# A change to a kernel

A Trainium2 kernel in Tile. Each change is traced through the code before it is run; then its result is given, and at the end why.

## The inputs

From the reference program:

~~~python
D_MODEL = 1024
BATCH = 1
SEQ = 1024
DEPTH = 1
CTX_LEN = 256
GRID_W = 64
HEAD_DIM = 64
BRANCH_WIDTH = 512
N_BRANCH = 3
A_HEADS = 8
A_KV_HEADS = 2
WINDOW = 128
B_HEADS = 8
B_KV_HEADS = 2
C_HEADS = 4
C_DK = 128
C_DV = 128
CHUNK = 64
BLOCK = 128
D_FF = 2816
CONV_W = 3
ROPE_THETA = 10000.0
AXIS_ROPE_DIM = HEAD_DIM // 2
N_MOD = 6
EPS = 1e-6
NEG_BIG = -1e30
PROJ_SIZES = (A_HEADS * HEAD_DIM, A_KV_HEADS * HEAD_DIM, A_KV_HEADS * HEAD_DIM,
              B_HEADS * HEAD_DIM, B_KV_HEADS * HEAD_DIM, B_KV_HEADS * HEAD_DIM,
              C_HEADS * C_DK, C_HEADS * C_DK, C_HEADS * C_DK, C_HEADS * C_DV, C_HEADS * C_DV,
              N_BRANCH * D_MODEL)
PROJ_WIDTH = sum(PROJ_SIZES)
kernel_name = 'hybrid_gated_swa_axial_hgrn2_dit'
_drawn_inputs = setup_inputs
def setup_inputs(seed: int = 0) -> dict:
    key = jax.random.key(seed)
    ks = jax.random.split(key, 22)
    nrm = lambda k, shape, s: jax.random.normal(k, shape, jnp.float32) * s
    L = DEPTH
    return {
        'x': nrm(ks[0], (BATCH, SEQ, D_MODEL), 1.0),
        'c': nrm(ks[1], (BATCH, D_MODEL), 1.0),
        'ctx': nrm(ks[2], (BATCH, CTX_LEN, D_MODEL), 1.0),
        'c_ctx': nrm(ks[3], (D_MODEL,), 1.0),
        'w_mod': nrm(ks[4], (L, D_MODEL, N_MOD * D_MODEL), 0.5 * D_MODEL ** -0.5),
        'b_mod': nrm(ks[5], (L, N_MOD * D_MODEL), 0.02),
        'norm_mix': 1.0 + nrm(ks[6], (L, D_MODEL), 0.05),
        'norm_ffn': 1.0 + nrm(ks[7], (L, D_MODEL), 0.05),
        'w_in': nrm(ks[8], (L, D_MODEL, PROJ_WIDTH), D_MODEL ** -0.5),
        'sink_a': nrm(ks[9], (L, A_HEADS), 0.5),
        'qn_b': 1.0 + nrm(ks[10], (L, HEAD_DIM), 0.05),
        'kn_b': 1.0 + nrm(ks[11], (L, HEAD_DIM), 0.05),
        'lb_fwd': nrm(ks[12], (L, C_HEADS * C_DK), 1.0),
        'lb_bwd': nrm(ks[13], (L, C_HEADS * C_DK), 1.0),
        'gn_c': 1.0 + nrm(ks[14], (L, C_DV), 0.05),
        'w_branch': nrm(ks[15], (L, N_BRANCH, BRANCH_WIDTH, D_MODEL), BRANCH_WIDTH ** -0.5),
        'w_out': nrm(ks[16], (L, D_MODEL, D_MODEL), D_MODEL ** -0.5),
        'w_up': nrm(ks[17], (L, D_MODEL, 2 * D_FF), D_MODEL ** -0.5),
        'w_dw': nrm(ks[18], (L, CONV_W, 2 * D_FF), CONV_W ** -0.5),
        'b_dw': nrm(ks[19], (L, 2 * D_FF), 0.02),
        'w_down': nrm(ks[20], (L, D_FF, D_MODEL), D_FF ** -0.5),
        'norm_final': 1.0 + nrm(ks[21], (D_MODEL,), 0.05),
    }
def setup_inputs(seed=0):
    import zlib
    import numpy as np
    out = dict(_drawn_inputs(seed))
    spreads = {}
    factors = {'ctx': 4.834,
     'b_mod': 2.888,
     'norm_mix': 6.753,
     'norm_ffn': 3.6,
     'sink_a': 8.0,
     'qn_b': 8.0,
     'kn_b': 8.0,
     'gn_c': 8.0,
     'b_dw': 22.115}
    for name, (base, spread) in spreads.items():
        noise = np.random.default_rng([zlib.crc32(name.encode()), seed]).standard_normal(out[name].shape)
        drawn = base * np.exp(spread * noise) if base else spread * noise
        out[name] = jnp.asarray(drawn.astype(out[name].dtype))
    for name, factor in factors.items():
        out[name] = (out[name] * factor).astype(out[name].dtype)
    return out
~~~

## The kernel

This version passes the check below. Parts that the changes do not touch are left out, as marked.

~~~python
import math
from contextlib import ExitStack
import numpy as np
import concourse.bass as bass
import concourse.tile as tile
from concourse import mybir
F32 = mybir.dt.float32
F32R = mybir.dt.float32r
U32 = mybir.dt.uint32
AF = mybir.ActivationFunctionType
ALU = mybir.AluOpType
AX = mybir.AxisListType
# ... lines 13 to 17 left out
L = 1024
LT = L // P
# ... lines 20 to 29 left out
GATES_A = 7
# ... lines 31 to 67 left out
def build(tc, ins, out):
    nc = tc.nc
    V, A, G, T, SP = nc.vector, nc.scalar, nc.gpsimd, nc.tensor, nc.sync
    with ExitStack() as top:
# ... lines 72 to 81 left out
        def cs(shape, name, dt=F32):
# ... lines 83 to 85 left out
        def mm2(name):
            return ps.tile([P, 2, 512], F32, tag="mm", name=name)
        def bank(tag, name, shape=(P, 4, P), dt=F32):
            return ps.tile(list(shape), dt, tag=tag, name=name)
        ones = cs([P, KT * 2], "ones")
        V.memset(ones, 1.0)
        mhalf = cs([P, 8], "mhalf")
        V.memset(mhalf, -0.5)
        cc = cs([P, KT, 2], "cc")
        lbr = cs([P, 8], "lbr")
        SP.dma_start(lbr, ins["lb"])
        SP.dma_start(cc, ins["cc"])
        tmpv = cs([P, KT, 2], "tmpv")
        scc = cs([P, KT, 2], "scc")
        gains = cs([P, 3, KT], "gains")
        SP.dma_start(gains, ins["gains"])
        bmod = cs([P, 48], "bmod")
# ... lines 103 to 105 left out
        gnc = cs([P, 1], "gnc")
        identr = ct([P, P], "identr", F32R)
        G.tensor_copy(identr, ident)
        mods = cs([P, 4, KT], "mods")
        af = cs([P, KT], "a_ffn")
        m01 = cs([P, KT, 2, 2], "m01")
        a01 = cs([P, KT, 2], "a01")
        lbs = cs([P, 3, 8], "lbs")
# ... lines 114 to 197 left out
        def rms_pow(r):
            V.tensor_scalar(out=r, in0=r, scalar1=1.0 / D, scalar2=EPS, op0=ALU.mult, op1=ALU.add)
            G.tensor_tensor(out=r, in0=r, in1=mhalf[:, :r.shape[1]], op=ALU.pow)
# ... lines 201 to 214 left out
        with ExitStack() as s0:
# ... lines 216 to 248 left out
            A.activation(tmpv, cc, AF.Sigmoid)
# ... lines 250 to 266 left out
            def turn(i):
                row = rows.pop(i)
# ... lines 269 to 396 left out
            def x_stats():
# ... lines 398 to 402 left out
                G.tensor_tensor(out=rl, in0=rl, in1=mhalf, op=ALU.pow)
# ... lines 404 to 419 left out
            def ctx_kv():
# ... lines 421 to 423 left out
                for br in range(2):
                    ws = [w_raw(ins["w_tm"][(br * 3 + 2) * 2 + kh], 4, 256) for kh in range(2)]
                    for tt in range(2):
                        z = bank("b", f"ckv{br}{tt}", (P, 256))
# ... lines 428 to 430 left out
                        kv = cp.tile([P, 256], F32, tag="ckvs", name=f"ckvs{br}{tt}", bufs=2)
                        if br == 0:
# ... lines 433 to 440 left out
                        SP.dma_start(kv_d[br][tt], kv)
# ... lines 442 to 446 left out
            xin.close()
            early = {("q", 0): proj("q", 0)}
            cp2 = Aligned(s0.enter_context(tc.tile_pool(name="cp2", bufs=1, reuse_waits="tile")))
            Fp = cF
            B = 1
            while B < LC:
                nb = LC // (2 * B)
                Kv = cK.rearrange("p d h (n r b) -> p d h n r b", r=2, b=B)
                Fv = Fp.rearrange("p d h (n r) -> p d h n r", r=2)
                for d in range(2):
                    K_ = Kv[:, d, :, :, d, :]
                    F_ = Fv[:, d, :, :, 1 - d, None].to_broadcast([P, CH, nb, B])
                    V.tensor_tensor(out=K_, in0=K_, in1=F_, op=ALU.mult)
                if 2 * B < LC:
                    Fn = cp2.tile([P, 2, CH, nb], F32, tag=f"cF{B}", name=f"cF{B}")
                    V.tensor_tensor(out=Fn, in0=Fv[:, :, :, :, 0], in1=Fv[:, :, :, :, 1], op=ALU.mult)
                    Fp = Fn
                B *= 2
            for h in range(CH):
                pt = bank("a", f"ckp{h}", (P, 2, 2, P))
                for d in range(2):
                    for c in range(2):
                        T.transpose(pt[:, d, c], cK[:, d, h, c * P:(c + 1) * P], ident)
                kt = cp2.tile([P, 2, 2, P], F32, tag="ckt", name=f"ckt{h}")
                A.copy(kt, pt)
                for d in range(2):
                    u = bank("b", f"cu{h}{d}", (P, P))
                    for c in range(2):
                        T.matmul(u, kt[:, d, c], cV[:, c, h], start=c == 0, stop=c == 1)
                    A.copy(st_ctx[:, h, d], u)
        def gate_unit(pool, n, i, mode, place=None, by=SP, func=None):
            w = w_unit(ins["w_cm"][U_C["gate"] + n * 8 + i], KT, P)
            for hf in range(2):
                if mode == "b":
                    z = bank("b", f"gz{n}{i}{hf}", (P, 512))
                else:
                    if hf == 0:
                        z2 = mm2(f"gz{n}{i}")
                    z = z2[:, hf]
                for k in range(KT):
                    gemm_cm(z, (w[0][:, k:k + 1], w[1][:, k:k + 1]), H, slice(hf * 512, hf * 512 + 512),
                            k0=k, first=k == 0, last=k == KT - 1)
                    if k < KT - 1:
                        yield
                if place is None or isinstance(place, tuple):
                    gs = pool.tile([P, 512], F32, name=f"gs{n}{i}{hf}",
                                   **(dict(tag=place[hf], bufs=1) if place else dict(tag="gs", bufs=2)))
                else:
                    gs = place[:, 0, hf * 512:hf * 512 + 512]
                if func is None:
                    A.copy(gs, z)
                else:
                    A.activation(gs, z, func)
                by.dma_start(gate_d[n, i][:, hf * 512:hf * 512 + 512], gs)
                yield
        def gate_units(pool, units, mode):
            for n, i in units:
                yield from gate_unit(pool, n, i, mode)
        def mod_rest(pool, js, bufs, gap=False):
            for j in js:
                acc = pool.tile([P, D], F32, tag="macc", name=f"macc{j}", bufs=1)
                for k in range(KT):
                    wm = pool.tile([P, D], F32, tag="wmr", name=f"wmr{j}{k}", bufs=bufs)
                    SP.dma_start(wm, ins["w_mod"][k * P:(k + 1) * P, (j + 2) * D:(j + 3) * D])
                    if k == 0:
                        V.tensor_scalar(out=acc, in0=wm, scalar1=scc[:, k, 0:1], scalar2=None, op0=ALU.mult)
                    else:
                        V.scalar_tensor_tensor(out=acc, in0=wm, scalar=scc[:, k, 0:1], in1=acc,
                                               op0=ALU.mult, op1=ALU.add)
                    yield
                if gap:
                    yield
                for hf in range(2):
                    pm2 = bank("a", f"pm2{j}{hf}")
                    for i in range(4):
                        T.transpose(pm2[:, i], acc[:, (hf * 4 + i) * P:(hf * 4 + i + 1) * P], ident)
                    V.reduce_sum(out=mods[:, j, hf * 4:hf * 4 + 4], in_=pm2, axis=AX.X)
                V.tensor_tensor(out=mods[:, j], in0=mods[:, j], in1=bmod[:, (j + 2) * 8:(j + 3) * 8], op=ALU.add)
                if j == 2:
                    V.scalar_tensor_tensor(out=af, in0=mods[:, 2], scalar=1.0, in1=gains[:, 1], op0=ALU.add, op1=ALU.mult)
# ... lines 527 to 533 stand in the diff
            SP.dma_start(masks, ins["hmask"])
            late = []
            for h in range(CH):
                late = hgrn_head(nc, c1, h, proj, early, mm2, bank, ident, masks, lb, oml, st_ctx, gnc, mhalf, y_d, late)
            for j, _ in enumerate(gate_unit(c1, *gates[0], "mm", c1.tile([P, 2, L], F32, tag="F1", name="g0"), G, AF.Sigmoid)):
                if late and j % 6 == 5:
                    late.pop(0)()
        stx.close()
        KQ = KT // 2
        LH = L // 2
        t1, t2 = slice(0, LH), slice(LH, L)
        def split(parts, src):
            A.copy(parts[0], src)
            V.tensor_tensor(out=parts[1], in0=src, in1=parts[0].bitcast(F32), op=ALU.subtract)
        def w_split(src, nk, ncol):
            cnt[0] += 1
            hi, lo = (wp.tile([P, 1024], F32R, tag=t, name=f"{t}{cnt[0]}", bufs=n)[:, :nk * ncol]
                      .rearrange("p (k n) -> p k n", k=nk) for t, n in (("wh", WH), ("wl", WL)))
            split((hi, lo), src)
            return hi, lo
        with ExitStack() as sp3:
            hs_ = Aligned(sp3.enter_context(tc.tile_pool(name="hs_", bufs=1, reuse_waits="tile")))
            p3 = Aligned(sp3.enter_context(tc.tile_pool(name="p3", bufs=2, side="right", reuse_waits="tile")))
            sub, add_ = ALU.subtract, ALU.add
            hb = {(a, b): [p[:, a * KQ:(a + 1) * KQ, (t1, t2)[b]] for p in H] for a in range(2) for b in range(2)}
            ht = {n: [hs_.tile([P, KQ, LH], F32R, tag=f"T{n}{p}", name=f"T{n}{p}") for p in "hl"] for n in (2, 1, 3, 4)}
            p3.tile([P, 512], F32, tag="hsq", name="hsq", bufs=1)
            p3.tile([P, 512], F32, tag="cs", name="cs0", bufs=1)
            p3.tile([P, 1024], F32, tag="s", name="s0", bufs=1)
            def ctile(nm):
                return p3.tile([P, 2, 512], F32, tag="c", name=f"c{nm}", bufs=5)
            def h_sums():
                f = {}
                def whole(a, b, k):
                    if (a, b) == (1, 1) or a == 0 and b * k != 2:
                        f[a, b, k] = ctile(f"h{a}{b}{k}")
                    else:
                        f[a, b, k] = p3.tile([P, 2, 512], F32, name=f"ch{a}{b}{k}", bufs=1,
                                             tag={(1, 2): "t12", (0, 0): "tbk", (0, 2): "tbq"}[b, k])
                    SP.dma_start(f[a, b, k], h_d[a * KQ + k:a * KQ + k + 2, :, (t1, t2)[b]].rearrange("k p t -> p k t"))
                def put(n, out, x, y, k):
                    V.tensor_tensor(out=out, in0=x, in1=y, op=sub)
                    split([p[:, k:k + 2] for p in ht[n]], out)
                for k in range(0, KQ, 2):
                    whole(0, 0, k)
                    whole(0, 1, k)
                    t = f[0, 0, k]
                    put(1, t, f[0, 1, k], t, k)
                for k in range(0, KQ, 2):
                    b, t = f[0, 1, k], f[0, 0, k]
                    whole(1, 1, k)
                    put(2, t, f[1, 1, k], t, k)
                    put(3, b, f[1, 1, k], b, k)
# ... lines 587 to 595 stand in the diff
            tabs = {}
            def table(nm):
                if nm not in tabs:
                    g = qnb if nm == "q" else knb
                    tabs[nm] = p3.tile([P, LT, 2, 2, 32], F32, tag=f"tb{nm}", name=f"tb{nm}", bufs=1)
                    for r in range(2):
                        V.tensor_tensor(out=tabs[nm][:, :, :, r], in0=cs, op=ALU.mult,
                                        in1=g[:, None, None, r * 32:(r + 1) * 32].to_broadcast([P, LT, 2, 32]))
                return tabs[nm]
            S_ORDER = ((0, 0), 1, 2, (1, 1), 3, (1, 0), 4)
            def pair(nm, W, regions, unit, drains, behind):
                def load(t, i, j):
                    ws = W(i, j)
                    n = 256 // len(ws)
                    for x, w in enumerate(ws):
                        SP.dma_start(t[:, :, x * n:(x + 1) * n], w)
                    return t
                def raw(i, j):
                    cnt[0] += 1
                    t = wp.tile([P, 1024], F32, tag="wr", name=f"wr{cnt[0]}", bufs=WR)
                    return load(t.rearrange("p (k n) -> p k n", k=KQ), i, j)
                s = p3.tile([P, 1024], F32, tag="s", name=f"s{nm}", bufs=1).rearrange("p (k n) -> p k n", k=KQ)
                def tt(out, x, y, op=sub):
                    V.tensor_tensor(out=out, in0=x, in1=y, op=op)
                    return out
                for q in range(7):
                    with tc.high_priority(offset=wprio[0] + SPRIO):
                        if q == 0:
                            src = raw(0, 0)
                        elif q == 1:
                            src = tt(load(s, 1, 0), s, raw(1, 1), add_)
                        elif q == 2:
                            src = tt(s, s, raw(0, 0))
                        elif q == 3:
                            r = raw(0, 1)
                            src = tt(r, r, s)
                        elif q == 4:
                            src = tt(s, raw(1, 1), s)
                        else:
                            src = raw(*((0, 1), (1, 1))[q - 5])
                        w = w_split(src, KQ, 256)
                    b = S_ORDER[q]
                    h = hb[b] if isinstance(b, tuple) else ht[b]
                    for x in range(len(regions(q))):
                        unit(regions(q)[x], w, h, x, q in (0, 1, 5))
                        if behind and x % (len(regions(q)) // 2) == 0:
                            behind.pop(0)()
                    drains(q)
            OUT = {0: "11", 1: "22", 2: "12", 3: "12", 4: "22", 5: "11", 6: "21"}
            def gate_group(gs):
                nm = f"g{gs[0][0]}{gs[0][1]}"
                z = [mm2(f"{nm}{x}") for x in range(2)]
                zc = []
                c = {}
                def regions(q):
                    if q == 5:
                        if not zc:
                            zc.extend(bank("ab"[x], f"{nm}c{x}", (P, 512)) for x in range(2))
                        return zc
                    z_ = z[q % 2 if q < 4 else 0]
                    return [z_[:, x] for x in range(2)]
                def unit(z, w, h, x, new):
                    on = dict(skip_group_check=True)
                    cs_ = slice(x * P, (x + 1) * P)
                    for k in range(KQ):
                        T.matmul(z, w[0][:, k, cs_], h[0][:, k], start=new and k == 0, stop=False, **on)
                        T.matmul(z, w[0][:, k, cs_], h[1][:, k], start=False, stop=False, **on)
                        T.matmul(z, w[1][:, k, cs_], h[0][:, k], start=False, stop=k == KQ - 1, **on)
                def drains(q):
                    x = OUT[q]
                    if x not in c:
                        c[x] = ctile(f"{nm}{x}")
                    z_ = z[q % 2 if q < 4 else 0]
                    if q in (0, 1, 2, 6):
                        A.copy(c[x], z_)
                    elif q == 5:
                        for y in range(2):
                            V.tensor_tensor(out=c[x][:, y], in0=zc[y], in1=c[x][:, y], op=add_)
                    else:
                        V.tensor_tensor(out=c[x], in0=z_, in1=c[x], op=add_)
                    if q >= 3:
                        n, i = gs[(int(x[0]) - 1) * 2]
                        SP.dma_start(gate_d[n, i:i + 2, :, (t1, t2)[int(x[1]) - 1]].rearrange("i p t -> p i t"), c[x])
                def W(i, j):
                    return [ins["w_cm"][U_C["gate"] + n * 8 + g].rearrange("p (k n) -> p k n", n=P)[:, j * KQ:(j + 1) * KQ]
                            for n, g in gs[2 * i:2 * i + 2]]
                pair(nm, W, regions, unit, drains, behind)
            def rope(x, nb, nh, tt, tab, nm):
                t12 = p3.tile([P, 2, nb, nh, 64], F32, tag="t12", name=f"t12{nm}", bufs=1)
                ts = slice(tt, tt + nb)
                for w in range(2):
                    if tab is None:
                        V.tensor_tensor(out=t12[:, w].rearrange("p t h (r c) -> p t (h r) c", r=2),
                                        in0=x.rearrange("p t (h c) -> p t h c", c=32),
                                        in1=cs[:, ts, w][:, :, None, :].to_broadcast([P, nb, nh * 2, 32]), op=ALU.mult)
                    else:
                        V.tensor_tensor(out=t12[:, w], in0=x.rearrange("p t (h e) -> p t h e", e=64), op=ALU.mult,
                                        in1=tab[:, ts, w].rearrange("p t r c -> p t (r c)")[:, :, None, :]
                                        .to_broadcast([P, nb, nh, 64]))
                xh = x.rearrange("p t (h e) -> p t h e", e=64)
                V.tensor_tensor(out=xh[:, :, :, 0:32], in0=t12[:, 0, :, :, 0:32], in1=t12[:, 1, :, :, 32:64], op=sub)
                V.tensor_tensor(out=xh[:, :, :, 32:64], in0=t12[:, 0, :, :, 32:64], in1=t12[:, 1, :, :, 0:32], op=add_)
            def finish(br, u, hf, c):
                nh = 4 if u < 2 else 2
                nb = 8 // nh
                def some_tiles(t):
                    nm = f"{br}{u}{hf * 4 + t}"
                    x = c[:, t:t + nb, :nh * 64]
                    if br == 1:
                        sq = p3.tile([P, nb, nh, 64], F32, tag="cs" if u < 2 and t // nb % 2 else "hsq",
                                     name=f"hsq{nm}", bufs=1)
                        A.activation(sq, x.rearrange("p t (h e) -> p t h e", e=64), AF.Square)
                        rs = p3.tile([P, nb, nh], F32, tag="hrs", name=f"hrs{nm}")
                        V.reduce_sum(out=rs, in_=sq, axis=AX.X)
                        V.tensor_scalar(out=rs, in0=rs, scalar1=1.0 / 64, scalar2=EPS, op0=ALU.mult, op1=ALU.add)
                        G.tensor_tensor(out=rs, in0=rs, in1=mhalf.rearrange("p (t h) -> p t h", t=nb), op=ALU.pow)
                        V.tensor_tensor(out=x.rearrange("p t (h e) -> p t h e", e=64),
                                        in0=x.rearrange("p t (h e) -> p t h e", e=64),
                                        in1=rs[:, :, :, None].to_broadcast([P, nb, nh, 64]), op=ALU.mult)
                    rope(x, nb, nh, hf * 4 + t, None if br == 0 else table("q" if u < 2 else "k"), nm)
                def store():
                    if u == 2:
                        SP.dma_start(kv_d[br][2 + hf * 4:6 + hf * 4].rearrange("t p n -> p t n"), c)
                    else:
                        SP.dma_start(q_d[br][hf * 4:hf * 4 + 4, :, u * 256:(u + 1) * 256].rearrange("t p n -> p t n"), c)
                behind.extend([(lambda t=t: some_tiles(t)) for t in range(0, 4, nb)] + [store])
            def tok_pair(a, b):
                nm = f"t{a[0]}{a[1]}"
                za, zb = (mm2(f"tm{nm}{x}").rearrange("p a (t n) -> p (a t) n", n=256) for x in range(2))
                zc = [None, None]
                c = {}
                def regions(q):
                    if q == 5 and zc[0] is None:
                        zc[:] = [bank("ab"[x], f"tm{nm}c{x}", (P, 2, 256)) for x in range(2)]
                    if q == 5:
                        return [zc[t // 2][:, t % 2] for t in range(4)]
                    z = (za, zb)[q % 2 if q < 4 else 0]
                    return [z[:, t] for t in range(4)]
                def unit(z, w, h, t, new):
                    wh, wl = w
                    hh_, hl_ = h
                    ts = slice(t * P, (t + 1) * P)
                    on = dict(skip_group_check=True)
                    for k in range(KQ):
                        T.matmul(z, hh_[:, k, ts], wh[:, k], start=new and k == 0 and t % 2 == 0, stop=False, **on)
                        T.matmul(z, hh_[:, k, ts], wl[:, k], start=False, stop=False, **on)
                        T.matmul(z, hl_[:, k, ts], wh[:, k], start=False, stop=k == KQ - 1, **on)
                def drains(q):
                    x = OUT[q]
                    if x not in c:
                        c[x] = ctile(f"{nm}{x}").rearrange("p a (t n) -> p (a t) n", n=256)
                    if q in (0, 1, 2, 6):
                        A.copy(c[x], (za, zb)[q % 2])
                    elif q == 5:
                        for y in range(2):
                            V.tensor_tensor(out=c[x][:, 2 * y:2 * y + 2], in0=zc[y], in1=c[x][:, 2 * y:2 * y + 2], op=add_)
                    else:
                        V.tensor_tensor(out=c[x], in0=(za, zb)[q % 2], in1=c[x], op=add_)
                    if q >= 3:
                        finish(*(a if x[0] == "1" else b), int(x[1]) - 1, c[x])
                def W(i, j):
                    br, u = (a, b)[i]
                    return [ins["w_tm"][(br * 3 + u) * 2 + j].rearrange("p (k n) -> p k n", n=256)]
                pair(nm, W, regions, unit, drains, behind)
# ... lines 760 to 772 stand in the diff
                gen = gate_units(ap_, units, "b")
                attention(tc, nc, ap_, br, ins, kv_d[br], q_d[br], y_d, mm2, bank, ident, identr, gen, nf)
                for _ in gen:
                    raise RuntimeError("filler left")
        hpool.close()
        f2s = ExitStack()
        f2 = Aligned(f2s.enter_context(tc.tile_pool(name="f2", bufs=1, side="right", reuse_waits="tile")))
        blk = {}
        for nm in ("11", "21", "12", "22"):
            blk[nm] = tuple(f2.tile([P, KQ, LH], F32R, tag=f"B{nm}{p}", name=f"B{nm}{p}") for p in "hl")
        fps = ExitStack()
        fp = Aligned(fps.enter_context(tc.tile_pool(name="fp", bufs=1, side="right", reuse_waits="tile")))
        xm = [fp.tile([P, L], F32, tag=f"xm{k}", name=f"xm{k}") for k in range(KT)]
        def half(i, hf):
            return tuple(t[:, i % KQ] for t in blk["12"[i // KQ] + "12"[hf]])
        with ExitStack() as sm:
            mp = Aligned(sm.enter_context(tc.tile_pool(name="mp", bufs=2, reuse_waits="tile")))
            mq = Aligned(sm.enter_context(tc.tile_pool(name="mq", bufs=1, reuse_waits="tile")))
            merge_up(tc, nc, mp, ins, gate_d, y_d, xm, half, w_unit, gemm_cm, mm2, mod_rest(mq, (0, 1), 1, True))
        pcs = top.enter_context(ExitStack())
        pc = Aligned(pcs.enter_context(tc.tile_pool(name="pc", bufs=1, reuse_waits="tile")))
        cw = pc.tile([P, 2 * FT, 4], F32, tag="cw", name="cw")
        SP.dma_start(cw, ins["conv"])
        ffs = ExitStack()
        ff = Aligned(ffs.enter_context(tc.tile_pool(name="ff", bufs=2, reuse_waits="tile")))
        def sumsq(pool, parts, src, i, name, n, NPOOL, eng=G):
            first = i in (0, NPOOL, KT - 1)
            sq = pool.tile([P, n], F32, tag="ss" if first and i < KT - 1 else "sq", name=f"ss{name}{i}",
                           bufs=3 if first and i < KT - 1 else 2)
            A.activation(sq, src, AF.Square)
            if first:
                parts.append(sq)
            else:
                e, q = (eng, parts[0]) if i < NPOOL else (V, parts[1])
                e.tensor_tensor(out=q, in0=q, in1=sq, op=ALU.add)
        def h_tile(k, hf, rp):
            t = xm[k][:, hf * LH:(hf + 1) * LH]
            bi = mods[:, 1, k:k + 1]
            finish_h(t, rp, af[:, k:k + 1], bi, *half(k, hf))
            A.activation(t, t, AF.Identity, bias=bi)
        def wo_half(hf, rp0=None):
            cols = slice(hf * LH, hf * LH + LH)
            ss = []
            for i in range(KT):
                w = w_unit(ins["w_out"][i], KT, P)
                z = bank("b", f"wo{hf}{i}", (P, 512))
                for k2 in range(2):
                    gemm_cm(z, [p[:, k2 * KQ:(k2 + 1) * KQ] for p in w], blk["12"[k2] + "12"[hf]], slice(0, LH),
                            first=k2 == 0, last=k2 == 1)
                xr = ff.tile([P, 512], F32, tag="o", name=f"xr{hf}{i}", bufs=6)
                SP.dma_start(xr, ins["xT"][i * P:(i + 1) * P, cols])
                V.scalar_tensor_tensor(out=xm[i][:, cols], in0=z, scalar=mods[:, 0, i:i + 1], in1=xr,
                                       op0=ALU.mult, op1=ALU.add)
                if i > 0:
                    SP.dma_start(xm_d[hf, i - 1], xm[i - 1][:, cols])
                sumsq(ff, ss, xm[i][:, cols], i, f"m{hf}", 512, 4)
                next(mr)
                if i == KT - 1:
                    next(mr)
                if rp0 is not None:
                    h_tile(i, 0, rp0)
            SP.dma_start(xm_d[hf, KT - 1], xm[KT - 1][:, cols])
            return rms_row(ff, ss, 512, f"m{hf}", "a")
        mr = mod_rest(ff, (2, 3), 2)
        rp = wo_half(1, wo_half(0))
        ffs.close()
        tss = ExitStack()
        tp = Aligned(tss.enter_context(tc.tile_pool(name="tp", bufs=1, reuse_waits="tile")))
        for nm in ("T3", "T1", "T2"):
            blk[nm] = tuple(tp.tile([P, KQ, LH], F32R, tag=f"{nm}{p}", name=f"{nm}{p}") for p in "hl")
        P1 = [None]
        pend = []
        def act_out(f, cc_):
            us = []
            for s in (1, 0):
                c_ = s * FT + f
                u = pc.tile([P, L], F32, tag="c", name=f"u{f}{s}", bufs=NC)
                o = 0
                for z in cc_[s]:
                    n = z.shape[-1]
# ... lines 853 to 870 left out
        def act_store():
            f, a_ = pend.pop(0)
# ... lines 873 to 933 left out
        def w_sums(f, W, ra, rg):
            p1 = P1[0]
            with tc.high_priority(offset=wprio[0]):
# ... lines 937 to 939 left out
                G.tensor_tensor(out=s12[:, 0], in0=rg[:, 0], in1=rg[:, 1], op=ALU.add)
                G.tensor_tensor(out=s12[:, 1], in0=s12[:, 0], in1=ra[:, 0], op=sub)
# ... lines 942 to 945 left out
                G.tensor_tensor(out=s34[:, 0], in0=ra[:, 0], in1=rg[:, 0], op=sub)
                G.tensor_tensor(out=s34[:, 1], in0=ra[:, 1], in1=s12[:, 1], op=sub)
                for nm, src in (("S3", s34[:, 0]), ("22", rg[:, 1]), ("S4", s34[:, 1])):
                    W[nm] = tuple(p1.tile([P, KQ * P], F32R, tag=f"v{p}", name=f"v{p}{nm}_{f}", bufs=5) for p in "hl")
# ... lines 950 to 963 left out
        def up_rest(f, z, w):
# ... lines 965 to 985 left out
            G.tensor_tensor(out=cg[:, t2], in0=p7, in1=p5, op=ALU.add)
# ... lines 987 to 1012 left out
        def stream(b, q, u):
            return fetch(pc.tile([P, 2, LH], F32, tag="c", name=f"b{b}_{q}_{u}", bufs=NC)[:, :nks[u]], b, u)
        def less(out, a, b):
            V.tensor_tensor(out=out, in0=a, in1=b, op=ALU.subtract)
        def act(q, u):
            t = pa.tile([P, 2, 2, LH], F32R, tag=f"ac{(q * UN + u) % NRING}", name=f"ac{q}_{u}")
# ... lines 1019 to 1081 left out
        after = ((0, 0, 0), (1, 4, 0), (1, 0, 0), (1, 0, 1), (1, 4, 1), (0, 0, 1))
        def final(nm, r, xt, o, n):
# ... lines 1084 to 1086 left out
            for k2 in range(4):
                for k in (2 * k2, 2 * k2 + 1):
# ... lines 1089 to 1092 left out
                    else:
                        A.activation(x_, x_, AF.Copy, scale=gk)
                        G.tensor_tensor(out=x_, in0=x_, in1=rs_, op=ALU.mult)
# ... lines 1096 to 1102 left out
        for q in range(6):
# ... lines 1104 to 1112 left out
            for u in range(UN):
# ... lines 1114 to 1121 left out
                if u >= 2 and q < 4:
                    tb, i = xload.pop(0)
# ... lines 1124 to 1177 left out
def forget(nc, pool, z, F, K, bounds, n, nm, tag=None):
# ... lines 1179 to 1181 left out
    nc.scalar.activation(s, z, AF.Sigmoid, scale=-1.0)
    nc.scalar.activation(F, z, AF.Sigmoid)
# ... lines 1184 to 1186 left out
def head_rms(nc, pool, z, nh, nm, mhalf):
    sq = pool.tile([P, 4, 64], F32, tag="hsq", name=f"hsq{nm}", bufs=2)
# ... lines 1189 to 1195 left out
def hgrn_head(nc, cp, h, proj, early, mm2, bank, ident, masks, lb, oml, st_ctx, gnc, mhalf, y_d, late):
    V, A, G, T, SP = nc.vector, nc.scalar, nc.gpsimd, nc.tensor, nc.sync
    def tl(shape, tag, bufs=1, dt=F32):
        return cp.tile(shape, dt, tag=tag, name=f"{tag}_{h}", bufs=bufs)
    def z_of(nm):
        return early.pop((nm, h)) if (nm, h) in early else proj(nm, h)
# ... lines 1202 to 1204 left out
    A.activation(sg, z, AF.Sigmoid)
# ... lines 1206 to 1208 left out
    for d, nm in ((0, "f"), (1, "b")):
# ... lines 1210 to 1212 left out
        if late:
            late.pop(0)()
# ... lines 1215 to 1228 left out
    A.activation(cg, z, AF.Sigmoid)
# ... lines 1230 to 1233 left out
    for lev in range(-1, 7):
        KC = cp.tile([P, L], F32, tag="KC", name=f"KC{h}_{lev}", bufs=2)
# ... lines 1236 to 1248 left out
        if lev < 6:
            pt = bank("a", f"sc{h}_{lev}", (P, LT, HB))
# ... lines 1251 to 1258 left out
        else:
            pt = bank("a", f"sc{h}_{lev}", (P, LT, HB))
# ... lines 1261 to 1266 left out
            for r in range(2):
                sl = slice(r * HB, (r + 1) * HB)
                A.copy(S[sl, :, (1 - r) * HB:(2 - r) * HB], pt[sl])
                G.tensor_copy(S[sl, :, sl], S64[sl])
# ... lines 1271 to 1286 left out
    for d in range(2):
        for g in (range(2) if d == 0 else (1, 0)):
            cs = [c for c in range(g * 4, g * 4 + 4) if c != (LT - 1 if d == 0 else 0)]
            pt = bank("b", f"kp{h}{d}{g}")
            for c in cs:
                T.transpose(pt[:, c - g * 4], KS[:, d, c * P:(c + 1) * P], ident)
            kt = cp.tile([P, 4, P], F32, tag="kt", name=f"kt{h}{d}{g}", bufs=2)
            a, b = cs[0] - g * 4, cs[-1] - g * 4 + 1
            A.copy(kt[:, a:b], pt[:, a:b])
            u = bank("b", f"u{h}{d}{g}")
            for c in cs:
                T.matmul(u[:, c - g * 4], kt[:, c - g * 4], Vt[:, c], start=True, stop=True)
            for c in (cs if d == 0 else cs[::-1]):
# ... lines 1300 to 1302 left out
    def norm(g, pt):
# ... lines 1304 to 1309 left out
        G.tensor_tensor(out=rs, in0=rs, in1=mhalf[:, :4], op=ALU.pow)
        V.tensor_tensor(out=yo, in0=pt, in1=rs[:, :, None].to_broadcast([P, 4, P]), op=ALU.mult)
        def turn():
# ... lines 1313 to 1318 left out
            (G if h == CH - 1 else SP).dma_start(y_d[2, h][:, sl], ys)
# ... lines 1320 to 1331 left out
def some(gen, n):
    for _ in range(n):
# ... lines 1334 to 1350 left out
def attention(tc, nc, ap_, br, ins, kv_d, q_d, y_d, mm2, bank, ident, identr, fill_gen, fill_steps):
    V, A, G, T, SP = nc.vector, nc.scalar, nc.gpsimd, nc.tensor, nc.sync
    def tl(shape, tag, nm, bufs=2, dt=F32):
        return ap_.tile(shape, dt, tag=tag, name=f"{tag}{br}_{nm}", bufs=bufs)
# ... lines 1355 to 1358 left out
    if br == 0:
# ... lines 1360 to 1365 left out
    def prep(k0):
# ... lines 1367 to 1373 left out
        for part, dst in ((0, KH), (1, KL)):
# ... lines 1375 to 1383 left out
            pt = bank("a", f"kt{br}{k0}{part}", (P, 2, 2, P), F32R)
# ... lines 1385 to 1389 left out
    def qprep(it):
# ... lines 1391 to 1397 left out
        pq = bank("a", f"pq{br}{it}", (P, 4, P), F32R)
# ... lines 1399 to 1403 left out
    def scores(it):
        tt, g = divmod(it, 2)
        QT = QTs.pop(it)
        if br == 0:
            yield from softmax_window(nc, tl, mm2, tt, g, f"{it}_", QT, KH, KL, band, snk, nsnk, res)
        else:
            yield from softmax_global(nc, tl, mm2, g, f"{it}_", QT, KH, KL, res, rs)
    def values(it, PT, kts):
        tt, g = divmod(it, 2)
        Rs = None
        po = bank("b", f"po{br}{it}", (P, 4, P))
# ... lines 1415 to 1419 left out
        for n, kt in enumerate(kts):
            if it in rs and n == 2:
                r = rs.pop(it)
                pr = bank("a", f"pr{br}{it}", (P, 2, P))
# ... lines 1424 to 1427 left out
            pp = bank("a", f"pp{br}{it}{kt}")
# ... lines 1429 to 1436 left out
            if len(prev) > PV_LAG:
                pv(*prev.pop(0))
# ... lines 1439 to 1451 left out
        (G if br and it >= n_it - 2 else SP).dma_start(y_d[br].rearrange("k p t -> p k t")[:, 2 * g:2 * g + 2, tt * P:(tt + 1) * P], yT)
# ... lines 1453 to 1463 left out
    weave((lead(), 10 + br), (some(fill_gen, FILL0), FILL0))
    fill_steps -= FILL0
    man = ExitStack()
    if MAN[br]:
        man.enter_context(tc.manual_schedule(engines={mybir.EngineType.PE}))
    for it in range(n_it):
        PT, kts = res.pop(it)
        if it + 2 < n_it:
            qprep(it + 2)
        a, b = (min(fill_steps, int(fill_steps * i / (n_it - SKEW[br]))) for i in (it, it + 1))
        weave((scores(it + 1), S_LEN * (4 + br)) if it + 1 < n_it else (None, 0),
# ... lines 1475 to 1477 left out
def softmax_window(nc, tl, mm2, tt, g, nm, QT, KH, KL, band, snk, nsnk, res):
    V, A, G, T = nc.vector, nc.scalar, nc.gpsimd, nc.tensor
# ... lines 1480 to 1487 left out
    for h in range(4):
# ... lines 1489 to 1501 left out
        if h % NB == NB - 1:
# ... lines 1503 to 1508 left out
            for j in range(h - NB + 1, h + 1):
                G.tensor_scalar(out=Ps[j][:, :nk], in0=Ps[j][:, :nk], scalar1=sm[:, j:j + 1], scalar2=1.0,
# ... lines 1511 to 1513 left out
def softmax_global(nc, tl, mm2, g, nm, QT, KH, KL, res, rs):
    V, A, G, T = nc.vector, nc.scalar, nc.gpsimd, nc.tensor
    it = int(nm.split("_")[0])
# ... lines 1517 to 1546 left out
    G.tensor_copy(rb, r[:, :, None].to_broadcast([P, 4, 64]))
# ... lines 1548 to 1551 left out
def merge_up(tc, nc, mp, ins, gate_d, y_d, mg, half, w_unit, gemm_cm, mm2, mr):
    V, A, G, T, SP = nc.vector, nc.scalar, nc.gpsimd, nc.tensor, nc.sync
    for j, n in enumerate((2, 0, 1)):
# ... lines 1555 to 1564 left out
        for i2 in range(4):
            w = w_unit(ins["w_branch"][n * 4 + i2], 4, 256)
            for i1 in range(2):
                i = i2 * 2 + i1
                z = mm2(f"br{n}{i}")
# ... lines 1570 to 1580 left out
                if not lead:
                    A.activation(s, s, AF.Sigmoid)
# ... lines 1583 to 1600 left out
def prepare(inputs):
# ... lines 1602 to 1642 left out
    bl, br = np.where(k >= q, z, -1e30), np.where(k <= q, z, -1e30)
    r["band"] = np.concatenate([z, z, bl, z, br, z, z, z, br], 1).astype(f)
# ... lines 1645 to 1648 left out
    cs = np.stack([np.cos(ang), np.sin(ang)], 1).astype(f)
    r["rope"] = np.ascontiguousarray(cs.reshape(LT, P, 2, 32).transpose(1, 0, 2, 3))
# ... lines 1651 to 1663 left out
~~~

## The check

Each version is built for the chip and then run in the instruction-level simulator with its race detector on. The run must end, and the outputs must be finite and agree with the reference within bounds. A version can fail by a data race, a semaphore race, a deadlock, NaN or inf, wrong values, a read of memory that it has not written, or a refusal by the build. The simulator fills memory that was never written with NaN and refuses most reads of bytes that still belong to an earlier tile. Tile gives a tile its slot at its first write; tiles of one tag take their slots in the order in which the code first writes them, while other ready work may be reordered; a deadlock over slots is found when the kernel is built. The race detector takes semaphore waits and drains, with what follows from them, as order. Queue order serves between TensorE's matmuls and transposes, except in the row-tile case below; on another engine it does not order a compute instruction's write after an earlier compute instruction's read, whatever the distance. It also counts as data races, when nothing orders them, two engines on one PSUM bank and 32-partition quadrant, reads included; two matmuls from different row tiles of one tiling mode into one bank and quadrant; and two Pool instructions in which different Q7 cores both read or both write the same 16 partitions, the cores being counted from each operand's start partition. A wait on an engine's compute instruction covers its earlier compute instructions. Most reads of SBUF or PSUM bytes last written under another tensor's name are refused, padding included.

## Change 1, to the kernel above

~~~diff
--- before.py
+++ after.py
@@ -527,7 +527,6 @@
                 yield
         wprio[0] = WPRIO
         gates = [(n, i) for n in (2, 0, 1) for i in range(KT)]
-        gates.insert(2, gates.pop())
         with ExitStack() as sc:
             c1 = Aligned(sc.enter_context(tc.tile_pool(name="c1", bufs=1, side="right", reuse_waits="tile")))
             masks = c1.tile([P, NMASK, HB], U32, tag="masks", name="masks")
@@ -587,9 +586,8 @@
                 for k in range(0, KQ, 2):
                     whole(1, 0, k)
                     put(4, f[0, 0, k], f[1, 0, k], f[0, 0, k], k)
-            for x in (1, 2):
-                for _ in gate_unit(p3, *gates[x], "mm", ("hsq", "cs"), G, AF.Sigmoid if x == 1 else None):
-                    pass
+            for _ in gate_unit(p3, *gates[1], "mm", ("hsq", "cs"), G, AF.Sigmoid):
+                pass
             h_sums()
             cs = p3.tile([P, LT, 2, 32], F32, tag="cs", name="cs", bufs=1)
             SP.dma_start(cs, ins["rope"])
@@ -760,13 +758,13 @@
             behind = []
             tok_pair((0, 2), (1, 2))
             tok_pair((0, 0), (0, 1))
-            gate_group(gates[3:7])
+            gate_group(gates[2:6])
             tok_pair((1, 0), (1, 1))
-            gate_group(gates[7:11])
+            gate_group(gates[6:10])
             while behind:
                 behind.pop(0)()
-        n0 = 11 + GATES_A
-        for br, units in ((0, gates[11:n0]), (1, gates[n0:])):
+        n0 = 10 + GATES_A
+        for br, units in ((0, gates[10:n0]), (1, gates[n0:])):
             with ExitStack() as sa:
                 ap_ = Aligned(sa.enter_context(tc.tile_pool(name=f"at{br}", bufs=2, side="right", reuse_waits="tile")))
                 nf = 16 * len(units)
~~~

### Trace

1. The diff, hunk by hunk.
 - Hunk 1 drops `gates.insert(2, gates.pop())`, which alters the order of a Python list only.
 - Hunk 2 replaces the loop over `gates[1]` and `gates[2]` by one `gate_unit` on `gates[1]`, with `Sigmoid` and the places `("hsq", "cs")`. It touches tags `hsq`, `cs`, one `mm` pair of PSUM banks, weight slots, and Pool-issued DMAs to `gate_d`.
 - Hunk 3 moves the slices to `gates[2:6]` and `gates[6:10]`, with `n0 = 10 + GATES_A` and units `gates[10:n0]` and `gates[n0:]`. It touches `gate_d`, the `b` banks, tag `gs` and the filler count `nf`.

2. The list. `KT` is D/P = 8 (`KQ = KT // 2`, and `LT` is also 8), so the list has 24 entries. Before the change, the last entry (1,7) moved to index 2: (2,0), (2,1), (1,7), (2,2) to (2,7), (0,0) to (0,7), (1,0) to (1,6). After it, the order is natural: (2,0) to (2,7), then (0,·), then (1,·).

3. Is every gate still computed exactly once? Index 0 goes to the `c1` call and gives (2,0). Index 1 goes to the `p3` call and gives (2,1). Slice 2:6 gives (2,2) to (2,5), and 6:10 gives (2,6), (2,7), (0,0), (0,1). `GATES_A = 7` makes n0 = 17, so 10:17 gives (0,2) to (0,7) and (1,0). 17:24 gives (1,1) to (1,7). The total is 1+1+4+4+7+7 = 24, with no gap and no double. All slabs of `gate_d` are therefore written.

4. Does `gate_group` still find pairs? Its store is `n, i = gs[(int(x[0]) - 1) * 2]` followed by `gate_d[n, i:i + 2, ...]`. For the first group, gs[0] = (2,2) and gs[2] = (2,4), covering i 2:4 and 4:6. For the second, gs[0] = (2,6) covers 6:8 and gs[2] = (0,0) covers 0:2. `W` takes `gs[2 * i:2 * i + 2]`, which yields the same neighbours. These are the same eight gates as the old slices 3:7 and 7:11, so both groups are textually equal to the former ones.

5. Is the activation right for the moved gate? The old call passed `AF.Sigmoid if x == 1 else None`, so (1,7) was stored raw. In `gate_units`, `gate_unit(pool, n, i, mode)` has `func=None`, so (1,7) is again stored raw through `A.copy(gs, z)`. (2,0) and (2,1) still get Sigmoid. `merge_up` applies `A.activation(s, s, AF.Sigmoid)` when `not lead`. The definition of `lead` is left out, but no gate changes between raw and activated, so whatever treatment each got still fits.

6. Does the removed unit take an ordering or an initialisation with it? It wrote `hsq` at hf = 0 and `cs` at hf = 1, each a one-buffer tag, and stored both through Pool DMA.
 - The next owner of `cs` is `cs = p3.tile(...)`, filled by `SP.dma_start(cs, ins["rope"])`. It must follow the release of gate (2,1)'s second half, which depends on that tile's Pool DMA. The remaining call supplies this tile, and Tile derives the wait from its own accessors.
 - The next `hsq` owner is `sq` in `finish`, written by `A.activation` over its full shape before `reduce_sum`.
 - No later code reads a tile of the removed call under another name, and the wait on (2,1)'s DMA is now direct instead of passing through (1,7)'s tile.

7. PSUM in that region. The single call takes one `mm2` tile of two banks, opened at hf = 0, filled by both halves and drained by `A.activation(gs, z, func)`. The first `tok_pair` then opens two `mm` tiles, whose first write waits for release. The removed call held one more such tile, so this region opens one `mm` tile fewer. The two halves live in separate banks: `[P, 2, 512]` fp32 is 2048 bytes per half per partition. By the Trainium skill's page on PSUM a start flag clears the `has_written` bits of a whole bank in the written quadrants, so opening half 1 leaves half 0 alone.

8. The filler count. `gate_unit` yields 7 times for k < 7 plus once after the DMA, per half, which is 16 per unit. Branch 0 still has 7 units and `nf = 112`. Branch 1 goes from 6 units (96) to 7 units (112). `nf = 16 * len(units)` follows the list.

9. Can `raise RuntimeError("filler left")` fire? Attention takes `FILL0` first, then splits the rest by `min(fill_steps, int(fill_steps * i / (n_it - SKEW[br])))`. The first trip's a is 0. A middle trip takes the difference of neighbouring values. On the last trip i = n_it, and for a nonnegative skew the value is clipped to `fill_steps`; at i equal to the denominator it is exact. The constants are not printed, but the formula is linear in `fill_steps` and was complete at 96 for this same skew. At 112 the sum is again the whole, so the generator stands at its last yield and the `for` loop finds nothing.

10. Can the extra unit deadlock branch 1 under `tc.manual_schedule(engines={PE})`, if `MAN[1]` is set? The gate's `b` bank opens at a half's first matmul and is released by `A.copy(gs, z)`, traced before the next half's first write. `po` opens once in `values` and its consumers follow within that iteration. In code order one gate bank and one `po` are open together, which also held at the old density. Weaving more filler shifts the interleave but in code order never opens a second gate bank ahead of the first one's drain. `gs` has two buffers, each freed by its own SP DMA. The weight tiles of unit u+1 wait at most for the matmuls of earlier units, which precede its own in PE order. Each wait points backwards, so no cycle forms. `w_unit`'s body is left out; branch 0 calls it seven times in the same form.

11. The moved DRAM write. (1,7) is now stored by SP from `gs`, like (1,6), and `merge_up` reads n = 1 last. The Trainium skill's DMA page says two DMAs through one engine are not ordered and a dependent one needs the completion semaphore. `gate_d` writes of (1,1) to (1,6) reach merge the same way, through Tile's dependency tracking over DRAM access. (1,7) has the same tensor and slice form, so that tracking yields its wait too.

12. Space and operands. `at1` gains no tag or buffer, since `gs` stays at 2; `p3` gains none. No new instruction form appears: in `gate_unit` the Pool engine still only issues DMAs, and PSUM is drained by ACT.

13. Weighing. Coverage, activation kind and step count all close by count. The riskiest new access is (1,7)'s bank and slot use within the denser weave of branch 1. It is closed by `A.copy(gs, z)` standing before the next half's first matmul, and by `nf = 16 * len(units)`. What remains is the unprinted scheduling of `weave` and `w_unit`. The forecast is a pass.

Verdict before the run: it passes the check (chance of passing: 90 in 100).

### Result

The version passed the check. It also gave the right result on a Trainium2 chip.

## Why change 1 passed

A near version produced NaN or inf:

~~~text
NonfiniteError: gate_d_103 has 131072 nan elements, 100%
~~~

From that version to this one:

~~~diff
--- before.py
+++ after.py
@@ -765,5 +765,5 @@
                 behind.pop(0)()
         n0 = 10 + GATES_A
-        for br, units in ((0, gates[11:n0]), (1, gates[n0:])):
+        for br, units in ((0, gates[10:n0]), (1, gates[n0:])):
             with ExitStack() as sa:
                 ap_ = Aligned(sa.enter_context(tc.tile_pool(name=f"at{br}", bufs=2, side="right", reuse_waits="tile")))
~~~

Dropping one `p3` gate unit moves every later boundary in `gates` down by one, so the easiest break is a gap between slices. With `gates.insert(2, gates.pop())` gone, the list runs (2,0) to (2,7), (0,0) to (0,7), (1,0) to (1,7). Index 0 is done in `c1` and index 1 by the single `gate_unit(p3, *gates[1], ...)`. `gates[2:6]` and `gates[6:10]` end at (0,1). `gates[10:n0]` with n0 = 17 starts at (0,2), and `gates[n0:]` takes the last seven: 1+1+4+4+7+7 = 24.

The near version had `gates[11:n0]`, which leaves out only index 10, gate (0,2). Its message reports 131072 NaN elements, 100%; that is 128 × 1024, exactly one gate slab, likely (0,2), since the message gives `gate_d_103` and no pair. Memory never written is filled with NaN, and nothing else writes that slab. The rule comes from the code and the check: each slab of `gate_d` needs one writer. Branch 0 would also have had six units, but `nf = 16 * len(units)` follows the list, so only the data was missing.

The moved gate (1,7) is stored raw in both versions, by `func=None`.

The trace in hindsight. Step 3 decided it: its count of 1+1+4+4+7+7 = 24 is exactly what the near version breaks by one. Recounted, the pairs in step 4, the raw storing of (1,7) in step 5, the 96 to 112 steps in step 8 and the ends of the split in step 9 hold. Step 10 rested partly on left-out lines (`w_unit`, `values`, `weave`, the buffer counts of tag `b`), and step 9 on unprinted `n_it`, `SKEW` and `FILL0`. The pass settles that no "filler left" error and no slot deadlock arises at 112 steps. The separate chip run gave the right result. Step 13 ranked the bank use of (1,7) as riskiest; the near run shows that slice coverage was the sharper risk.

To carry over. When a change removes or moves an item of a work list that is cut by literal indices, list the items of every slice and check that each output slab is written exactly once.
